# A change to a kernel

A Trainium2 kernel in Tile. Each change is traced through the code before it is run; then its result is given, and at the end why.

## The inputs

From the reference program:

~~~python
D_MODEL = 1024
BATCH = 1
SEQ = 512
DEPTH = 1
MEM_LEN = 256
MLA_HEADS = 8
QK_NOPE = 64
QK_ROPE = 32
V_HEAD = 64
Q_LORA = 256
KV_LORA = 256
ROPE_THETA = 10000.0
Q_BLOCK = 128
S5_GROUP_CH = 16
S5_WIDTH = 512
S5_GROUPS = S5_WIDTH // S5_GROUP_CH
S5_STATE = 64
DT_MIN = 1e-3
DT_MAX = 1e-1
XATTN_HEADS = 4
XATTN_HEAD_DIM = 128
N_EXPERTS = 64
TOP_K = 8
N_EXPERT_GROUPS = 8
TOPK_GROUPS = 4
EXPERT_FF = 256
SHARED_FF = 256
ROUTED_SCALE = 2.5
MOE_BLOCK = 128
LN_EPS = 1e-5
RMS_EPS = 1e-6
DEEPNORM_ALPHA = (2.0 * DEPTH) ** 0.25
DEEPNORM_BETA = (8.0 * DEPTH) ** -0.25
IN_SIZES = (Q_LORA, KV_LORA, QK_ROPE, S5_WIDTH, D_MODEL, D_MODEL)
IN_WIDTH = sum(IN_SIZES)
IN_OFFSETS = tuple(int(v) for v in np.cumsum(IN_SIZES)[:-1])
kernel_name = "hybrid_mla_s5_gated_deepnorm_moe"
_first_inputs = setup_inputs
_narrow_inputs = setup_inputs
~~~

## The kernel

This version passes the check below. Parts that the changes do not touch are left out, as marked.

~~~python
import math
from contextlib import ExitStack
import numpy as np
import concourse.bass as bass
from concourse import mybir
from concourse._compat import with_exitstack
from concourse.masks import make_identity
F32 = mybir.dt.float32
F32R = mybir.dt.float32r
F16 = mybir.dt.float16
BF16 = mybir.dt.bfloat16
I32 = mybir.dt.int32
AF = mybir.ActivationFunctionType
OP = mybir.AluOpType
# ... lines 15 to 17 left out
P = 128
T = 512
NT = T // P
D = 1024
KD = D // P
MEM = 256
NMT = MEM // P
# ... lines 25 to 31 left out
GI = 16
STEP = 4
CHUNKS = T // STEP
XH = 4
NE = 64
NG = 8
# ... lines 38 to 41 left out
RMS_EPS = 1e-6
# ... lines 43 to 45 left out
O_Q = 0
O_KV = 256
O_KR = 512
O_U = 544
# ... lines 50 to 62 left out
def layer(ctx, tc, x, mem, positions, w_in, q_norm_g, kv_norm_g, w_uq, w_ukv, w_mla_o,
# ... lines 64 to 67 left out
    V, S, G, PE = nc.vector, nc.scalar, nc.gpsimd, nc.tensor
    def dump(name, ap):
        if DBG is not None and name in DBG:
            nc.sync.dma_start(DBG[name], ap.bitcast(F32) if ap.dtype == F32R else ap)
    const = ctx.enter_context(tc.tile_pool(name="const", bufs=1))
    ring = ctx.enter_context(tc.tile_pool(name="ring", bufs=1))
    keep = ctx.enter_context(tc.tile_pool(name="keep", bufs=1))
    psum = ctx.enter_context(tc.tile_pool(name="psum", bufs=1, space=PSUM))
    dram = ctx.enter_context(tc.tile_pool(name="scratch", bufs=1, space=DRAM))
    def acc(name):
        return psum.tile([P, 512], F32, tag="acc", bufs=4, name=name)
    def aux(name):
        return psum.tile([P, 512], F32, tag="aux", bufs=2, name=name)
    def trp(name):
        return psum.tile([P, 512], F32, tag="tr", bufs=2, name=name)
    def load(src, name, shape, place=None):
        pool, tag, bufs = place or (ring, "wraw", 2)
        t = pool.tile([P, 2048], F32, tag=tag, bufs=bufs, name=name)
        a, b = shape
# ... lines 87 to 103 stand in the diff
    def project(units, outs, lhs, rhs):
        n = sum(z[0].shape[1] for z in units)
        k0 = 0
        for u in units:
            kn = u[0].shape[1]
            for i, o in enumerate(outs):
                for k in range(kn):
                    lh, ll = lhs(i, k0 + k, u[0][:, k], u[1][:, k])
                    rh, rl = rhs(i, k0 + k, u[0][:, k], u[1][:, k])
                    mm3(o, lh, ll, rh, rl, k0 + k == 0, k0 + k == n - 1)
            k0 += kn
    def cols_of(m):
        return slice(m * P, (m + 1) * P)
    def by_weight(i, k, h, l):
        return h[:, cols_of(i)], l[:, cols_of(i)]
    def whole(i, k, h, l):
        return h, l
    def mm3(o, lh, ll, rh, rl, start, stop):
        PE.matmul(o, lh, rh, start=start, stop=False)
        PE.matmul(o, lh, rl, start=False, stop=False)
        PE.matmul(o, ll, rh, start=False, stop=stop)
    def rsqrt(name, v, eps):
        n = v.shape[1]
        w = const.tile([P, 4, 4], F32, tag="rsq", bufs=4, name=name)
        ve, y, t = w[:, 0, :n], w[:, 1, :n], w[:, 2, :n]
        yi = w[:, 3, :n]
        V.tensor_scalar(ve, v, float(eps), None, OP.add)
        V.tensor_single_scalar(yi.bitcast(I32), ve.bitcast(I32), 1, OP.arith_shift_right)
        V.tensor_scalar(y.bitcast(I32), yi.bitcast(I32), -1.0, float(0x5F3759DF), OP.mult, OP.add)
        for _ in range(3):
            if n == 1:
                V.scalar_tensor_tensor(t, y, ve, y, OP.mult, OP.mult)
            else:
                V.tensor_tensor(t, y, y, OP.mult)
                V.tensor_tensor(t, t, ve, OP.mult)
            V.tensor_scalar(t, t, -0.5, 1.5, OP.mult, OP.add)
            V.tensor_tensor(y, y, t, OP.mult)
        return y
    ident = const.tile([P, P], F32, name="ident")
# ... lines 143 to 147 left out
    G.affine_select(out=causal, in_=causal, compare_op=OP.is_ge, fill=-BIG, base=0,
                    pattern=[[-1, P]], channel_multiplier=1)
# ... lines 150 to 156 left out
    xh = keep.tile([P, KD, T], F32R, tag="big", bufs=2, name="xh")
    xl = keep.tile([P, KD, T], F32R, tag="big", bufs=2, name="xl")
# ... lines 159 to 166 left out
    rows = const.tile([52, P], F32, name="rows")
    r0 = 0
    COL = {}
    for nm, a in (("q", q_norm_g), ("kv", kv_norm_g), ("l1g", ln1_g), ("l1b", ln1_b), ("mg", mem_ln_g),
                  ("mb", mem_ln_b), ("l2g", ln2_g), ("l2b", ln2_b)):
        n = a.shape[1] // P
# ... lines 173 to 175 left out
    tp = trp("rowst")
    PE.transpose(tp[:, :52], rows[:52, :], ident[:52, :52])
    cols = const.tile([P, 52], F32, name="cols")
    V.tensor_copy(cols, tp[:, :52])
    def col(nm, k):
        return cols[:, COL[nm] + k:COL[nm] + k + 1]
# ... lines 182 to 190 stand in the diff
    inv_row = const.tile([1, P], F32, name="inv_row")
    G.memset(inv_row, 0.0)
    inv = np.float32(10000.0) ** (-np.arange(0, ROPE, 2, dtype=np.float32) / np.float32(ROPE))
    for i in range(ROPE // 2):
        G.memset(inv_row[:, 64 + i:P:16], float(inv[i]))
    G.tensor_scalar(inv_row[:, 96:112], inv_row[:, 96:112], -1.0, None, OP.mult)
    trn_row = const.tile([1, P], F32, name="trn_row")
    G.memset(trn_row, 0.0)
    G.memset(trn_row[:, 64:96], 0.25)
    rc = const.tile([P, 2], F32, name="rope_cols")
    tp = trp("ropec")
    PE.transpose(tp[:, 0:1], inv_row, ident[:1, :1])
    PE.transpose(tp[:, 1:2], trn_row, ident[:1, :1])
    V.tensor_copy(rc, tp[:, 0:2])
    def reduce_angle(ang, k, turn):
        V.tensor_scalar(k, ang, 1.0 / TWO_PI, turn, OP.mult, OP.add)
        V.tensor_scalar(k, k, MAGIC, None, OP.add)
        V.tensor_scalar(k, k, MAGIC, None, OP.subtract)
# ... lines 209 to 216 stand in the diff
    V.tensor_scalar(ang[h64], ang[h64], rc[h64, 0:1], None, OP.mult)
    rk = posi.bitcast(F32)
    reduce_angle(ang[h64], rk[h64], rc[h64, 1:2])
    ph = const.tile([P, 1], F32, name="phase")
    V.tensor_scalar(ph, rc[:, 1:2], TWO_PI, None, OP.mult)
    V.tensor_scalar(ang[h64], ang[h64], ph[h64], PI_MAX, OP.add, OP.min)
    V.tensor_scalar(ang[h64], ang[h64], -PI_MAX, None, OP.max)
    S.activation(cs[h64], ang[h64], AF.Sin)
# ... lines 225 to 230 stand in the diff
    ldt = s5.tile([GI, 2], F32, name="ldt")
    G.dma_start(ldt, s5_log_dt[0].rearrange("(a b) -> a b", b=2))
    V.tensor_copy(nat[:, 2, :].rearrange("p (a b) -> p a b", a=2), ldt.unsqueeze(2).to_broadcast([GI, 2, 64]))
    tp = trp("s5p")
    PE.transpose(tp[:, 0:GI], nat[:, 0, :], ident[:GI, :GI])
    PE.transpose(tp[:, GI:2 * GI], nat[:, 1, :], ident[:GI, :GI])
    PE.transpose(tp[:, 2 * GI:3 * GI], nat[:, 2, :], ident[:GI, :GI])
    sp = s5.tile([P, 16, GI], F32, name="sp")
# ... lines 239 to 241 left out
    V.tensor_copy(sp[:, 0:3, :], tp[:, 0:3 * GI].rearrange("p (a b) -> p a b", a=3))
# ... lines 243 to 301 left out
    NI = 8
# ... lines 303 to 325 left out
    for c, src in ((0, s5_c_re), (1, s5_c_im)):
# ... lines 327 to 330 left out
        tp = trp(f"cstT{c}")
        for n in range(4):
            PE.transpose(tp[:, n * P:(n + 1) * P], cn[:, n].rearrange("p a b -> p (a b)"), ident)
        tv = tp.rearrange("p (a b h) -> p a b h", b=2, h=16)
# ... lines 335 to 366 left out
    for Q in range(4):
# ... lines 368 to 377 left out
        pkc = aux(f"pkc{Q}")
# ... lines 379 to 383 left out
        ks = s5.tile([P, QG, 16], F32, tag="ks", bufs=2, name=f"ks{Q}")
        V.tensor_copy(ks, kc)
        for b in range(2):
            r = slice(b * 64, b * 64 + 32)
            dv = dsb.rearrange("p (a b h) -> p a b h", b=2, h=16)[r, qs, b, :]
            t = tmp3[r, :QG * 16].rearrange("p (a b) -> p a b", a=QG)
            V.tensor_tensor(t, dv, dmask[r].unsqueeze(1).to_broadcast([32, QG, 16]), OP.mult)
            V.tensor_tensor(ks[r], ks[r], t, OP.add)
        for b in range(2):
# ... lines 393 to 404 stand in the diff
        for k in range(4):
            gi = 4 * n + k
            PE.transpose(tp[:, k * P:(k + 1) * P], ujs[:, 2 * gi:2 * gi + 2].rearrange("p a b c -> p (a b c)"), ident)
        (S.copy if n % 2 else V.tensor_copy)(U[:, 4 * n:4 * n + 4].rearrange("p a i j -> p a j i"),
                                             tp.rearrange("p (a j i) -> p a j i", a=4, i=NI))
    ys = s5.tile([P, STEP, 2 * GI, 16], F32, tag="uy", name="ys")
    for hf in range(2):
        gs = slice(hf * HG, (hf + 1) * HG)
        vv = s5.tile([P, 2, HG, NI + 1, NJ], F32, tag="vv", name=f"vv{hf}")
        V.memset(vv[:, :, :, 0, :], 0.0)
        for qu in range(2):
            Q = 2 * hf + qu
            for c in range(2):
                pv = aux(f"pv{Q}{c}")
# ... lines 419 to 454 left out
        for qu in range(2):
            Q = 2 * hf + qu
            w = factors(Q, 1, cst, -1, f"om{Q}")
            om = ims[Q].rearrange("p c g (b s h) -> p c g b s h", b=2, h=16)
            for b, r in enumerate(halves):
                for c in range(2):
                    (S.copy if b else G.tensor_copy)(om[r, c, :, b], w[r, c])
            py = aux(f"py{Q}")
            for k in range(QG):
                o = py[:, k * P:(k + 1) * P]
                PE.matmul(o, U[:, Q * QG + k].rearrange("p i j -> p (i j)"), tzs[Q][:, :, :, k, :], start=True, stop=False)
                for c in range(2):
                    PE.matmul(o, vv[:, c, qu * QG + k, 0:NI, :].rearrange("p i j -> p (i j)"),
                              ims[Q][:, c, k, :], start=False, stop=(c == 1))
# ... lines 469 to 496 stand in the diff
    for a, b in ((96, 80), (112, 64), (32, 16), (48, 0)):
        V.tensor_copy(krw[:, :, a:a + 16], krw[:, :, b:b + 16].bitcast(F32))
    pk = aux("pk")
    for k in range(KD):
# ... lines 501 to 507 stand in the diff
    S.copy(kr2[64:96], kr[96:128])
    S.copy(kr2[96:128], kr[64:96])
    V.tensor_tensor(kr[h64], kr[h64], kr2[h64], OP.add)
    dump("kr", kr[h64])
    def gates():
        sg = []
        for i, c0 in enumerate((O_GA, O_GA + 512, O_GB, O_GB + 512)):
            wg = w_cols(c0, f"wg{i}")
            pg = [acc(f"pg{i}{m}") for m in range(4)]
            project(wg, pg, by_weight, lambda m, k, h, l: (xh[:, k, :], xl[:, k, :]))
            for m in range(4):
                g = c2(f"sg{i}{m}")
                S.activation(g, pg[m], AF.Sigmoid)
                sg.append(g)
        return sg
    sg = gates()
    yT = keep.tile([P, 2, 4, T], F32R, tag="big", bufs=2, name="yT")
    for n in range(4):
        tp = trp(f"yT{n}")
        for s in range(STEP):
            PE.transpose(tp[:, s * P:(s + 1) * P], ys[:, s, 8 * n:8 * n + 8, :].rearrange("p g h -> p (g h)"), ident)
        for s in range(STEP):
            src = tp[:, s * P:(s + 1) * P].rearrange("p (i j) -> p i j", i=NI)
            h, l = (yT[:, z, n, :].rearrange("p (j i s) -> p s i j", i=NI, s=STEP)[:, s] for z in range(2))
            split(h, l, src)
    s5k.close()
    dump("yT", yT)
    at_stack = ExitStack()
    att = at_stack.enter_context(tc.tile_pool(name="att", bufs=1))
# ... lines 537 to 542 stand in the diff
        split(uh[:, k, :, 0:96], ul[:, k, :, 0:96], wr[:, k])
        for z in (uh, ul):
            G.tensor_copy(z[:, k, :, 96:112], z[:, k, :, 80:96].bitcast(F32))
            G.tensor_copy(z[:, k, :, 112:128], z[:, k, :, 64:80].bitcast(F32))
    wr = load(w_ukv[0].rearrange("(k p) n -> p k n", p=P), "wukv", (2, 1024)).rearrange("p k (h z c) -> p k h z c", h=HEADS, z=2)
    kvh, kvl = (z.rearrange("p (v k) (h c) -> p v k h c", v=2, h=HEADS) for z in hilo("wukv", (4, 512)))
    for v in range(2):
        for k in range(2):
            split(kvh[:, v, k], kvl[:, v, k], wr[:, k, :, v, :])
    vt = att.tile([P, NT, HEADS * VH], F32, name="vt")
    for t in range(NT):
        pv = acc(f"pvv{t}")
        for k in range(2):
            a, b = (z[:, 1, k].rearrange("p h c -> p (h c)") for z in (kvh, kvl))
            mm3(pv, cT[:, 0, 2 + k, t * P:(t + 1) * P], cT[:, 1, 2 + k, t * P:(t + 1) * P], a, b, k == 0, k == 1)
# ... lines 558 to 583 left out
        S.activation(pr, ps, AF.Exp, bias=st[:, 1:2], scale=scale, accum_out=st[:, 2:3])
        V.reciprocal(st[:, 3:4], st[:, 2:3])
        V.tensor_scalar(pr, pr, st[:, 3:4], None, OP.mult)
    aT = keep.tile([P, 2, 4, T], F32R, tag="big", bufs=2, name="aT")
    heads(0)
    for hp in range(HEADS // 2):
        if hp + 1 < HEADS // 2:
            heads(hp + 1)
        po = aux(f"po{hp}")
        for j in range(2):
            h = 2 * hp + j
            pt = att.tile([P, NT, NT, P], F32, tag="pt", bufs=2, name=f"pt{h}")
            for qb in range(NT):
                n = (qb + 1) * P
                ps = acc(f"ps{h}{qb}")
                PE.matmul(ps[:, :n], qT[h][:, qb * P:(qb + 1) * P], kT[h][:, :n], start=True, stop=False)
                PE.matmul(ps[:, n - P:n], identb, causal, start=False, stop=True)
                pr = att.tile([P, T], F32, tag="pr", bufs=2, name=f"pr{h}{qb}")
                softmax(att, f"sm{h}{qb}", ps[:, :n], n, 96.0 ** -0.5, pr[:, :n])
                tp = trp(f"prT{h}{qb}")
                for kb in range(qb + 1):
                    PE.transpose(tp[:, kb * P:(kb + 1) * P], pr[:, kb * P:(kb + 1) * P], ident)
                (S.copy if qb % 2 else V.tensor_copy)(pt[:, qb, 0:qb + 1, :],
                                                      tp[:, :n].rearrange("p (a b) -> p a b", b=P))
            for kb in range(NT):
                PE.matmul(po[j * 64:j * 64 + 64, kb * P:], vt[:, kb, h * VH:(h + 1) * VH], pt[:, kb:, kb, :],
# ... lines 610 to 620 stand in the diff
        G.dma_start(a, x[0, t * P:(t + 1) * P, :])
        xr.append(a)
    def residual(w_list, kn, lh, ll, name, scale):
        for nh in range(2):
            w = w_list(nh)
            pr = [acc(f"{name}{nh}{t}") for t in range(NT)]
            project(w, pr, lambda t, k, h, l: (lh(k, t), ll(k, t)), whole)
            for t in range(NT):
                V.scalar_tensor_tensor(xr[t][:, nh * 512:(nh + 1) * 512], xr[t][:, nh * 512:(nh + 1) * 512], scale, pr[t],
                                       OP.mult, OP.add)
    def normalize(a, name):
        st = const.tile([P, 2, 6], F32, tag="bn", bufs=4, name=name + "s")
        mv = const.tile([P, 2], F32, tag="mv", bufs=4, name=name + "m")
# ... lines 634 to 638 left out
    def transposed(a, name, g, b, h, l, pool):
        for q in range(2):
            tp = trp(f"{name}T{q}")
            tf = pool.tile([P, 4, P], F32, tag="tf", bufs=2, name=f"{name}f{q}")
            for k in range(4):
                kk = 4 * q + k
                PE.transpose(tp[:, k * P:(k + 1) * P], a[:, kk * P:(kk + 1) * P], ident)
            for k in range(4):
                kk = 4 * q + k
                S.activation(tf[:, k, :], tp[:, k * P:(k + 1) * P], AF.Identity, scale=col(g, kk), bias=col(b, kk))
            V.tensor_copy(h[:, 4 * q:4 * q + 4, :], tf)
            V.tensor_tensor(l[:, 4 * q:4 * q + 4, :], tf, h[:, 4 * q:4 * q + 4, :].bitcast(F32), OP.subtract)
    def affine_rows(g, b, scale, name, pool):
        o = []
        for i, src in enumerate((g, b)):
            t = pool.tile([P, D], F32, tag="gb", bufs=2, name=f"{name}{i}")
            nc.sync.dma_start(t, src[0:1, :].to_broadcast([P, D]))
            if scale != 1.0:
# ... lines 657 to 700 stand in the diff
    for t in range(NT):
        normalize(xr[t], f"ln1_{t}")
        transposed(xr[t], f"x1_{t}", "l1g", "l1b", x1h[:, :, t * P:(t + 1) * P], x1l[:, :, t * P:(t + 1) * P], post)
        G.tensor_tensor(xr[t], xr[t], ga, OP.mult)
        G.tensor_tensor(xr[t], xr[t], ba, OP.add)
    dump("x1h", x1h)
    dump("x1l", x1l)
# ... lines 708 to 714 stand in the diff
    project(w, [z[:, :MEM] for z in pk], by_weight, lambda m, k, h, l: (mmT[:, 0, k, :], mmT[:, 1, k, :]))
    for m in range(XH):
        S.copy(kx[:, m, :], pk[m][:, :MEM])
    w = w_half(w_kv, 512, "wxv")
    pv = [acc(f"pxv{t}") for t in range(NMT)]
    project(w, pv, lambda t, k, h, l: (mmT[:, 0, k, cols_of(t)], mmT[:, 1, k, cols_of(t)]), whole)
    for t in range(NMT):
        S.copy(vx[:, t, :], pv[t])
    w_q = w_xq[0].rearrange("(k p) n -> p k n", p=P)
    w = w_half(w_q, 0, "wxq")
    qx = []
# ... lines 726 to 735 stand in the diff
            tp = trp(f"pxT{m}{tt}")
            ps = acc(f"pxs{m}{tt}")
            for j in range(2):
                t = 2 * tt + j
                PE.matmul(ps[:, j * MEM:(j + 1) * MEM], qx[m][:, t * P:(t + 1) * P], kx[:, m, :], start=True, stop=True)
            for j in range(2):
                t = 2 * tt + j
                pr = post.tile([P, MEM], F32, tag="prx", bufs=2, name=f"prx{m}{t}")
                softmax(post, f"smx{m}{t}", ps[:, j * MEM:(j + 1) * MEM], MEM, 128.0 ** -0.5, pr)
                for b in range(NMT):
                    PE.transpose(tp[:, (2 * b + j) * P:(2 * b + j + 1) * P], pr[:, b * P:(b + 1) * P], ident)
            (S.copy if tt else V.tensor_copy)(pt[:, :, 2 * tt * P:(2 * tt + 2) * P],
                                              tp.rearrange("p (b j) -> p b j", b=NMT))
# ... lines 749 to 758 stand in the diff
        for nh in range(2):
            po = acc(f"pxr{t}{nh}")
            for k in range(XH):
# ... lines 762 to 767 stand in the diff
    ga, ba = affine_rows(ln2_g, ln2_b, 1.0, "ln2", post)
    for t in range(NT):
        normalize(xr[t], f"ln2_{t}")
        transposed(xr[t], f"x2_{t}", "l2g", "l2b", x2h[:, :, t * P:(t + 1) * P], x2l[:, :, t * P:(t + 1) * P], post)
        G.tensor_tensor(xr[t], xr[t], ga, OP.mult)
        G.tensor_tensor(xr[t], xr[t], ba, OP.add)
# ... lines 774 to 797 stand in the diff
                    channel_multiplier=0)
    tri = rt.tile([P, P], BF16, name="tri")
    G.memset(tri, 0.0)
    G.affine_select(out=tri, in_=tri, compare_op=OP.is_ge, fill=1.0, base=0, pattern=[[-1, P]], channel_multiplier=1)
    ones = rt.tile([P, P], BF16, name="ones")
    G.memset(ones, 1.0)
    bias = rt.tile([P, NE], F32, name="bias")
# ... lines 805 to 822 stand in the diff
    V.tensor_tensor(sel, sc, bias.unsqueeze(1).to_broadcast([P, NT, NE]), OP.add)
    dump("sel", sel)
    sg8 = sel.rearrange("p t (g c) -> p (t g) c", c=8)
    two = rt.tile([P, NT * NG, 28], F32, name="two")
    o = 0
    for d in range(1, 8):
        V.tensor_tensor(two[:, :, o:o + 8 - d], sg8[:, :, 0:8 - d], sg8[:, :, d:8], OP.add)
# ... lines 830 to 844 stand in the diff
    gm = r4("gm", NG)
    V.tensor_scalar(gm, grk, 3.5, None, OP.is_lt)
    gneg = r4("gneg", NG)
    V.tensor_scalar(gneg, gm, -1.0, BIG, OP.add, OP.mult)
    gmb = gm.rearrange("p t g -> p (t g)").unsqueeze(2).to_broadcast([P, NT * NG, 8])
    gnb = gneg.rearrange("p t g -> p (t g)").unsqueeze(2).to_broadcast([P, NT * NG, 8])
# ... lines 851 to 877 left out
    V.tensor_tensor(wgt, wgt, wsum.unsqueeze(2).to_broadcast([P, NT, NE]), OP.mult)
    for i in range(3):
        V.tensor_copy(vals[:, :, :, 2 + i], wgt)
        if i < 2:
            V.tensor_tensor(wgt, wgt, vals[:, :, :, 2 + i], OP.subtract)
            V.tensor_scalar(wgt, wgt, 2048.0, None, OP.mult)
    posm = r4("posm")
    V.scalar_tensor_tensor(posm, pp[:, :NT * NE].rearrange("p (t e) -> p t e", t=NT), 1.0, msk, OP.add, OP.mult)
    posh = moe.tile([P, NT, NE], F16, name="posh")
    V.tensor_scalar(posh, posm, -1.0, None, OP.add)
    cmax = rt.tile([P, 1], F32, name="cmax")
    V.tensor_reduce(cmax, pc[:, :NE], AX.X, OP.max)
    over = moe.tile([P, 1], I32, name="over")
# ... lines 891 to 897 stand in the diff
        oh_ = moe.tile([P, NT, P], F16, tag="onehot", bufs=2, name=name)
        V.tensor_tensor(oh_, iota.unsqueeze(1).to_broadcast([P, NT, P]), posn.to_broadcast([P, NT, P]), OP.is_equal)
        return oh_
    def place_of(pi_, j, e):
        oh_ = onehot(None, posh[:, :, e:e + 1], f"oneh{e}")
        for t in range(NT):
            PE.matmul(pi_[:, 5 * j:5 * j + 5], oh_[:, t, :], vals[:, t, e, :], start=(t == 0), stop=(t == NT - 1))
    def placed(pi_, n, io, wo, name):
        pv = pi_[:, 0:5 * n].rearrange("p (e c) -> p e c", c=5)
        f = moe.tile([P, 8, 5], F32, tag="fi", bufs=2, name=name)[:, :n]
        V.tensor_copy(f, pv)
        V.scalar_tensor_tensor(io, f[:, :, 0], float(T), f[:, :, 1], OP.add, OP.add)
        V.scalar_tensor_tensor(wo, f[:, :, 4], 1.0 / 2048, f[:, :, 3], OP.mult, OP.add)
        V.scalar_tensor_tensor(wo, wo, 1.0 / 2048, f[:, :, 2], OP.mult, OP.add)
    BATCH = 8
    pi_ = aux("pidx0")
# ... lines 914 to 930 stand in the diff
    def halves_of(e, z):
        h, l = hilo(f"eg{e}{z}", (4, 512))
        for j in range(2):
            split(h[:, 2 * j:2 * j + 2], l[:, 2 * j:2 * j + 2], raw[e][0][:, 4 * z + 2 * j:4 * z + 2 * j + 2])
        wsp[e, z] = h, l
    def turn(e):
        xg = xgs[e % 3]
        h, l = (moe.tile([P, KD, P], F32R, tag=f"xg{z}", bufs=2, name=f"xg{z}{e}") for z in "hl")
        for z in range(2):
            tp = trp(f"xgT{e}{z}")
            for k in range(4):
                PE.transpose(tp[:, k * P:(k + 1) * P], xg[:, 4 * z + k::KD], ident)
            split(h[:, 4 * z:4 * z + 4, :], l[:, 4 * z:4 * z + 4, :], tp.rearrange("p (a b) -> p a b", a=4))
        xgt[e] = h, l
# ... lines 945 to 956 left out
    def turned(h, name):
        tp = trp(f"hT{name}")
        for k in range(2):
            PE.transpose(tp[:, k * P:(k + 1) * P], h[:, k::2], ident)
        hT_ = moe.tile([P, 2, P], F32, tag="hT", bufs=2, name=f"hT{name}")
        S.copy(hT_, tp[:, 0:2 * P].rearrange("p (a b) -> p a b", a=2))
        return hT_
    def down(hT_, wd, w, ix, name):
        y = moe.tile([P, D], F32, tag="y", bufs=3, name=f"y{name}")
        for nh in range(2):
            po = acc(f"pd{name}{nh}")
            for k in range(2):
                PE.matmul(po, hT_[:, k, :], wd[:, k, nh * 512:(nh + 1) * 512], start=(k == 0), stop=(k == 1))
            o = y[:, nh * 512:(nh + 1) * 512]
            if nh:
                S.activation(o, po, AF.Copy, scale=w)
            else:
                V.tensor_scalar(o, po, w, None, OP.mult)
# ... lines 975 to 993 stand in the diff
        for nh in range(2):
            po = acc(f"psd{t}{nh}")
            for k in range(2):
                mm3(po, hh[:, k, t * P:(t + 1) * P], hl[:, k, t * P:(t + 1) * P], wd[0][:, k, nh * 512:(nh + 1) * 512],
                    wd[1][:, k, nh * 512:(nh + 1) * 512], k == 0, k == 1)
            o = xr[t][:, nh * 512:(nh + 1) * 512]
            V.scalar_tensor_tensor(o, o, ALPHA, po, OP.mult, OP.add)
        G.dma_start(yd[t * P:(t + 1) * P, :], xr[t])
    halves_of(0, 0)
# ... lines 1003 to 1010 stand in the diff
            hts[e - 1] = turned(hs.pop(e - 1), e - 1)
        gate_up(e, 1)
        hs[e] = gated(pgus.pop(e), e)
        if e + 1 < NE:
            halves_of(e + 1, 0)
            turn(e + 1)
        if e:
            down(hts.pop(e - 1), raw.pop(e - 1)[1], ws[:, e - 1:e], idx[:, e - 1:e], e - 1)
        if e + 1 < NE:
            halves_of(e + 1, 1)
        b0, j = e - e % BATCH + BATCH, e % BATCH
        if b0 < NE and j < BATCH // 2:
            if j == 0:
                pi_ = aux(f"pidx{e}")
# ... lines 1025 to 1030 left out
    with tc.For_i(0, n_over, 1) as e:
# ... lines 1032 to 1034 left out
        V.tensor_copy(vcol, vals[:, :, bass.ds(e, 1), :].rearrange("p t o c -> p t (o c)"))
        w_gu = w_exp_gu[0, bass.ds(e, 1)].rearrange("o (p k) n -> p (o k) n", k=KD)
        w_d = w_exp_down[0, bass.ds(e, 1)].rearrange("o (p k) n -> p (o k) n", k=2)
        gu = [load(w_gu[:, 4 * z:4 * z + 4, :], f"og{z}", (4, 512)) for z in range(2)]
        wd = load(w_d, "od", (2, 1024), (ering, "en", 1))
        for b in range(1, NT):
            pb_ = moe.tile([P, NT, 1], F16, tag="pcb", bufs=1, name=f"pcb{b}")
            V.tensor_scalar(pb_[:, :, 0], pcol, float(-P * b), None, OP.add)
            oh_ = onehot(None, pb_, f"oneo{b}")
            po = trp(f"oidx{b}")
            for t in range(NT):
                PE.matmul(po[:, 0:5], oh_[:, t, :], vcol[:, t, :], start=(t == 0), stop=(t == NT - 1))
            ix = moe.tile([P, 1], I32, tag="ixo", bufs=1, name=f"ixo{b}")
# ... lines 1048 to 1054 stand in the diff
                    PE.transpose(tp[:, k * P:(k + 1) * P], xgs[0][:, 4 * z + k::KD], ident)
                S.copy(xgo[:, 4 * z:4 * z + 4, :], tp.rearrange("p (a b) -> p a b", a=4))
            pgu = acc(f"pguo{b}")
# ... lines 1058 to 1064 stand in the diff
        G.tensor_tensor(xr[t], xr[t], ga, OP.mult)
        G.tensor_tensor(xr[t], xr[t], ba, OP.add)
        nc.sync.dma_start(out[0, t * P:(t + 1) * P, :], xr[t])
_INS = ["x", "mem", "positions", "w_in", "q_norm_g", "kv_norm_g", "w_uq", "w_ukv", "w_mla_o", "s5_a_re", "s5_a_im",
        "s5_log_dt", "s5_b_re", "s5_b_im", "s5_c_re", "s5_c_im", "s5_d", "w_s5_glu", "w_out", "ln1_g", "ln1_b",
        "mem_ln_g", "mem_ln_b", "w_xq", "w_xkv", "w_xo", "ln2_g", "ln2_b", "w_router", "router_bias", "w_exp_gu",
        "w_exp_down", "w_sh_gu", "w_sh_down", "ln3_g", "ln3_b"]
def kernel(**inputs):
# ... lines 1073 to 1077 left out
    for name in _INS:
        a = np.ascontiguousarray(inputs[name])
        arrays[f"in_{name}_dram"] = a
        args.append(nc.dram_tensor(f"in_{name}_dram", a.shape, mybir.dt.from_np(a.dtype), kind="ExternalInput").ap())
    args.append(nc.dram_tensor("out_0_dram", (1, T, D), F32, kind="ExternalOutput").ap())
# ... lines 1083 to 1086 left out
~~~

## The check

Each version is built for the chip and then run in the instruction-level simulator with its race detector on. The run must end, and the outputs must be finite and agree with the reference within bounds. A version can fail by a data race, a semaphore race, a deadlock, NaN or inf, wrong values, a read of memory that it has not written, or a refusal by the build. The simulator fills memory that was never written with NaN and refuses most reads of bytes that still belong to an earlier tile. Tile gives a tile its slot at its first write; tiles of one tag take their slots in the order in which the code first writes them, while other ready work may be reordered; a deadlock over slots is found when the kernel is built.

## Change 1, to the kernel above

~~~diff
--- before.py
+++ after.py
@@ -87,17 +87,18 @@
         v = t[:, :a * b].rearrange("p (a b) -> p a b", a=a)
         nc.sync.dma_start(v, src)
         return v
-    def hilo(name, shape, bufs=2):
+    def hilo(name, shape, place=None):
         a, b = shape
-        h = ring.tile([P, 2048], F32R, tag="whi", bufs=bufs, name=name + "h")
-        l = ring.tile([P, 2048], F32R, tag="wlo", bufs=bufs, name=name + "l")
+        pool, bufs = place or (ring, 2)
+        h = pool.tile([P, 2048], F32R, tag="whi", bufs=bufs, name=name + "h")
+        l = pool.tile([P, 2048], F32R, tag="wlo", bufs=bufs, name=name + "l")
         return tuple(z[:, :a * b].rearrange("p (a b) -> p a b", a=a) for z in (h, l))
     def split(h, l, src):
         S.copy(h, src)
         V.tensor_tensor(l, src, h.bitcast(F32), OP.subtract)
-    def weight(src, name, shape):
+    def weight(src, name, shape, place=None):
         r = load(src, name + "r", shape)
-        h, l = hilo(name, shape)
+        h, l = hilo(name, shape, place)
         with tc.high_priority(offset=AHEAD):
             split(h, l, r)
         return h, l
@@ -182,9 +183,9 @@
     w_inv = w_in[0].rearrange("(k p) n -> p k n", p=P)
     def w_cols(c0, name):
         return [weight(w_inv[:, 4 * q:4 * q + 4, c0:c0 + 512], f"{name}{q}", (4, 512)) for q in range(2)]
-    c2_stack = ExitStack()
-    c2p = c2_stack.enter_context(tc.tile_pool(name="c2p", bufs=1))
-    cq_stack = ExitStack()
+    c2_stack, cf_stack, cq_stack = ExitStack(), ExitStack(), ExitStack()
+    c2p = c2_stack.enter_context(tc.tile_pool(name="c2p", bufs=1, side="right"))
+    cfp = cf_stack.enter_context(tc.tile_pool(name="cfp", bufs=1, side="right"))
     mla = cq_stack.enter_context(tc.tile_pool(name="mla", bufs=1))
     def c2(name, dt=F32):
         return c2p.tile([P, T], dt, tag="c2", bufs=17, name=name)
@@ -209,8 +210,8 @@
         for c in (PI_A, PI_B, PI_C):
             V.scalar_tensor_tensor(ang, k, -c, ang, OP.mult, OP.add)
     cs = mla.tile([P, T], F32, name="cs")
-    posi = mla.tile([P, T], I32, tag="m2", bufs=3, name="posi")
-    ang = mla.tile([P, T], F32, tag="m2", bufs=3, name="ang")
+    posi = cfp.tile([P, T], I32, tag="m2", bufs=3, name="posi")
+    ang = cfp.tile([P, T], F32, tag="m2", bufs=3, name="ang")
     h64 = slice(64, 128)
     nc.sync.dma_start(posi[h64], positions[0:1, :].to_broadcast([64, T]))
     V.tensor_copy(ang[h64], posi[h64])
@@ -225,6 +226,34 @@
     dump("cs", cs[h64])
     s5k = ExitStack()
     s5 = s5k.enter_context(tc.tile_pool(name="s5", bufs=1))
+    ujs = s5.tile([P, 2 * GI, STEP, 16], F32, tag="uy", name="ujs")
+    wu = w_cols(O_U, "wu")
+    pu = [acc(f"pu{s}") for s in range(STEP)]
+    project(wu, pu, lambda i, k, h, l: (xh[:, k, i::STEP], xl[:, k, i::STEP]), whole)
+    for s in range(STEP):
+        S.copy(ujs[:, :, STEP - 1 - s, :], pu[s].rearrange("p (g h) -> p g h", h=16))
+    cf = cfp.tile([P, 4, T], F32, name="cf")
+    wq = w_cols(O_Q, "wqkv")
+    ssq = const.tile([P, NT, 2], F32, name="ssq")
+    pls = [acc(f"pl{t}") for t in range(NT)]
+    project(wq, pls, lambda i, k, h, l: (xh[:, k, cols_of(i)], xl[:, k, cols_of(i)]), whole)
+    for t in range(NT):
+        pl = pls[t]
+        c = cfp.tile([P, 512], F32, tag="m2", bufs=3, name=f"lat{t}")
+        for j in range(2):
+            S.activation(c[:, j * 256:(j + 1) * 256], pl[:, j * 256:(j + 1) * 256], AF.Square,
+                         accum_out=ssq[:, t, j:j + 1])
+        ms = const.tile([P, 2], F32, tag="ms", bufs=2, name=f"ms{t}")
+        V.tensor_scalar(ms, ssq[:, t, :], 1.0 / 256, None, OP.mult)
+        rs = rsqrt(f"rms{t}", ms, RMS_EPS)
+        for j in range(2):
+            S.activation(c[:, j * 256:(j + 1) * 256], pl[:, j * 256:(j + 1) * 256], AF.Copy, scale=rs[:, j:j + 1])
+        tp = trp(f"cT{t}")
+        for k in range(4):
+            PE.transpose(tp[:, k * P:(k + 1) * P], c[:, k * P:(k + 1) * P], ident)
+        for k in range(4):
+            g = col("q", k) if k < 2 else col("kv", k - 2)
+            S.activation(cf[:, k, cols_of(t)], tp[:, cols_of(k)], AF.Copy, scale=g)
     nat = s5.tile([P, 4, P], F32, tag="fac", name="nat")[:GI]
     G.dma_start(nat[:, 0, :], s5_a_re[0].rearrange("(a b) p -> a (b p)", b=2))
     G.dma_start(nat[:, 1, :], s5_a_im[0].rearrange("(a b) p -> a (b p)", b=2))
@@ -393,12 +422,6 @@
             for s_ in range(STEP):
                 sh = (STEP - 1 - s_) * 16
                 nc.sync.dma_start(tzs[Q][b * 64 + sh:b * 64 + 64, b, s_], ks[b * 64:b * 64 + 64 - sh])
-    ujs = s5.tile([P, 2 * GI, STEP, 16], F32, tag="uy", name="ujs")
-    wu = w_cols(O_U, "wu")
-    pu = [acc(f"pu{s}") for s in range(STEP)]
-    project(wu, pu, lambda i, k, h, l: (xh[:, k, i::STEP], xl[:, k, i::STEP]), whole)
-    for s in range(STEP):
-        S.copy(ujs[:, :, STEP - 1 - s, :], pu[s].rearrange("p (g h) -> p g h", h=16))
     U = s5.tile([P, GI, NI, NJ], F32, name="U")
     for n in range(4):
         tp = trp(f"uT{n}")
@@ -469,28 +492,6 @@
             g0 = 2 * Q * QG
             S.activation(ys[:, :, g0:g0 + 8, :].rearrange("p s g h -> p g s h"),
                          py.rearrange("p (g s h) -> p g s h", s=STEP, h=16), AF.Gelu_apprx_tanh)
-    cf = mla.tile([P, 4, T], F32, name="cf")
-    wq = w_cols(O_Q, "wqkv")
-    ssq = const.tile([P, NT, 2], F32, name="ssq")
-    pls = [acc(f"pl{t}") for t in range(NT)]
-    project(wq, pls, lambda i, k, h, l: (xh[:, k, cols_of(i)], xl[:, k, cols_of(i)]), whole)
-    for t in range(NT):
-        pl = pls[t]
-        c = mla.tile([P, 512], F32, tag="m2", bufs=3, name=f"lat{t}")
-        for j in range(2):
-            S.activation(c[:, j * 256:(j + 1) * 256], pl[:, j * 256:(j + 1) * 256], AF.Square,
-                         accum_out=ssq[:, t, j:j + 1])
-        ms = const.tile([P, 2], F32, tag="ms", bufs=2, name=f"ms{t}")
-        V.tensor_scalar(ms, ssq[:, t, :], 1.0 / 256, None, OP.mult)
-        rs = rsqrt(f"rms{t}", ms, RMS_EPS)
-        for j in range(2):
-            S.activation(c[:, j * 256:(j + 1) * 256], pl[:, j * 256:(j + 1) * 256], AF.Copy, scale=rs[:, j:j + 1])
-        tp = trp(f"cT{t}")
-        for k in range(4):
-            PE.transpose(tp[:, k * P:(k + 1) * P], c[:, k * P:(k + 1) * P], ident)
-        for k in range(4):
-            g = col("q", k) if k < 2 else col("kv", k - 2)
-            S.activation(cf[:, k, cols_of(t)], tp[:, cols_of(k)], AF.Copy, scale=g)
     krr = load(w_inv[:, :, O_KR:O_KR + ROPE], "krr", (KD, ROPE))
     krw = ring.tile([P, 2048], F32R, tag="whi", bufs=2, name="krw")[:, :KD * P].rearrange("p (a b) -> p a b", a=KD)
     split(krw[:, :, 64:96], krw[:, :, 0:32], krr)
@@ -501,7 +502,7 @@
         PE.matmul(pk, krw[:, k, :], xh[:, k, :], start=(k == 0), stop=False)
         PE.matmul(pk, krw[:, k, :], xl[:, k, :], start=False, stop=(k == KD - 1))
     kr = mla.tile([P, T], F32, name="kr")
-    kr2 = mla.tile([P, T], F32, tag="m2", bufs=3, name="kr2")
+    kr2 = cfp.tile([P, T], F32, tag="m2", bufs=3, name="kr2")
     S.copy(kr[h64], pk[0:64])
     V.tensor_tensor(kr[h64], pk[h64], kr[h64], OP.add)
     V.tensor_tensor(kr[h64], kr[h64], cs[h64], OP.mult)
@@ -537,6 +538,9 @@
     cT = att.tile([P, 2, 4, T], F32R, name="cT")
     for j in range(2):
         split(cT[:, 0, 2 * j:2 * j + 2], cT[:, 1, 2 * j:2 * j + 2], cf[:, 2 * j:2 * j + 2])
+    cf_stack.close()
+    r2_stack = ExitStack()
+    r2 = r2_stack.enter_context(tc.tile_pool(name="ring2", bufs=1, side="right"))
     wr = load(w_uq[0].rearrange("(k p) n -> p k n", p=P), "wuq", (2, 768)).rearrange("p k (h c) -> p k h c", h=HEADS)
     uh, ul = (z.rearrange("p a (h c) -> p a h c", h=HEADS) for z in hilo("wuq", (2, 1024)))
     for k in range(2):
@@ -610,11 +614,30 @@
                           start=(kb == 0), stop=(kb == NT - 1))
         split(aT[:, 0, hp], aT[:, 1, hp], po)
     dump("aT", aT)
+    w_g = w_s5_glu[0].rearrange("(k p) n -> p k n", p=P)
+    for mg in range(2):
+        wg = weight(w_g[:, :, D + mg * 512:D + (mg + 1) * 512], f"wgg{mg}", (4, 512), (r2, 1))
+        for m in range(4):
+            M = 4 * mg + m
+            pg = aux(f"pgl{M}")
+            for k in range(4):
+                mm3(pg, wg[0][:, k, cols_of(m)], wg[1][:, k, cols_of(m)], yT[:, 0, k], yT[:, 1, k], k == 0, k == 3)
+            sgl = att.tile([P, T], F32, tag="sgl", bufs=2, name=f"sgl{M}")
+            S.activation(sgl, pg, AF.Sigmoid)
+            G.tensor_tensor(sg[8 + M], sg[8 + M], sgl, OP.mult)
+        wv = weight(w_g[:, :, mg * 512:(mg + 1) * 512], f"wgv{mg}", (4, 512), (r2, 1))
+        for m in range(4):
+            M = 4 * mg + m
+            pv = aux(f"pval{M}")
+            for k in range(4):
+                mm3(pv, wv[0][:, k, cols_of(m)], wv[1][:, k, cols_of(m)], yT[:, 0, k], yT[:, 1, k], k == 0, k == 3)
+            V.tensor_tensor(sg[8 + M], pv, sg[8 + M], OP.mult)
+    r2_stack.close()
     at_stack.close()
     cq_stack.close()
+    xrp = ctx.enter_context(tc.tile_pool(name="xrp", bufs=1))
     po_stack = ExitStack()
     post = po_stack.enter_context(tc.tile_pool(name="post", bufs=1))
-    xrp = ctx.enter_context(tc.tile_pool(name="xrp", bufs=1, side="right"))
     xr = []
     for t in range(NT):
         a = xrp.tile([P, D], F32, name=f"xr{t}")
@@ -657,44 +680,34 @@
                 G.tensor_scalar(t, t, scale, None, OP.mult)
             o.append(t)
         return o
-    mmT = post.tile([P, 2, KD, MEM], F32R, name="mmT")
+    mmT = post.tile([P, 2, KD, MEM], F32R, tag="mmT", name="mmT")
     for t in range(NMT):
-        a = post.tile([P, D], F32, tag="memt", bufs=1, name=f"mem{t}")
+        a = post.tile([P, D], F32, tag="gb", bufs=2, name=f"mem{t}")
         G.dma_start(a, mem[0, t * P:(t + 1) * P, :])
         normalize(a, f"lnm_{t}")
         transposed(a, f"mm_{t}", "mg", "mb", mmT[:, 0, :, t * P:(t + 1) * P], mmT[:, 1, :, t * P:(t + 1) * P], post)
     w_o = w_mla_o[0].rearrange("(k p) n -> p k n", p=P)
-    w_g = w_s5_glu[0].rearrange("(k p) n -> p k n", p=P)
-    mh, ml = [None] * KD, [None] * KD
+    mh, ml = [], []
     for mg in range(2):
         wa = weight(w_o[:, :, mg * 512:(mg + 1) * 512], f"wo{mg}", (4, 512))
-        wg = weight(w_g[:, :, D + mg * 512:D + (mg + 1) * 512], f"wgg{mg}", (4, 512))
-        pa = [acc(f"pa{mg}{m}") for m in range(4)]
-        project([wa], pa, by_weight, lambda m, k, h, l: (aT[:, 0, k], aT[:, 1, k]))
-        for m in range(4):
-            ga = sg[4 * mg + m]
-            V.tensor_tensor(ga, pa[m], ga, OP.mult)
-        pg = [acc(f"pgl{mg}{m}") for m in range(4)]
-        project([wg], pg, by_weight, lambda m, k, h, l: (yT[:, 0, k], yT[:, 1, k]))
-        for m in range(4):
-            gb = sg[8 + 4 * mg + m]
-            sgl = post.tile([P, T], F32, tag="sgl", bufs=2, name=f"sgl{mg}{m}")
-            S.activation(sgl, pg[m], AF.Sigmoid)
-            G.tensor_tensor(gb, gb, sgl, OP.mult)
-        wv = weight(w_g[:, :, mg * 512:(mg + 1) * 512], f"wgv{mg}", (4, 512))
-        pv = [acc(f"pval{mg}{m}") for m in range(4)]
-        project([wv], pv, by_weight, lambda m, k, h, l: (yT[:, 0, k], yT[:, 1, k]))
         for m in range(4):
             M = 4 * mg + m
-            ga, gb = sg[M], sg[8 + M]
-            V.tensor_tensor(gb, pv[m], gb, OP.mult)
-            V.tensor_tensor(ga, ga, gb, OP.add)
-            mh[M], ml[M] = c2(f"mh{M}", F32R), c2(f"ml{M}", F32R)
-            split(mh[M], ml[M], ga)
+            pa = acc(f"pa{M}")
+            for k in range(4):
+                mm3(pa, wa[0][:, k, cols_of(m)], wa[1][:, k, cols_of(m)], aT[:, 0, k], aT[:, 1, k], k == 0, k == 3)
+            ga = sg[M]
+            V.tensor_tensor(ga, pa, ga, OP.mult)
+            V.tensor_tensor(ga, ga, sg[8 + M], OP.add)
+            h, l = c2(f"mh{M}", F32R), c2(f"ml{M}", F32R)
+            split(h, l, ga)
+            mh.append(h)
+            ml.append(l)
     w_ov = w_out[0].rearrange("(k p) n -> p k n", p=P)
     residual(lambda nh: [weight(w_ov[:, 4 * q:4 * q + 4, nh * 512:(nh + 1) * 512], f"wout{nh}{q}", (4, 512))
                          for q in range(2)], KD,
              lambda k, t: mh[k][:, t * P:(t + 1) * P], lambda k, t: ml[k][:, t * P:(t + 1) * P], "pout", ALPHA)
+    c2_stack.close()
+    ering = ctx.enter_context(tc.tile_pool(name="ering", bufs=1, side="right"))
     x1h = keep.tile([P, KD, T], F32R, tag="big", bufs=2, name="x1h")
     x1l = keep.tile([P, KD, T], F32R, tag="big", bufs=2, name="x1l")
     ga, ba = affine_rows(ln1_g, ln1_b, ALPHA, "ln1", post)
@@ -708,7 +721,7 @@
     w_kv = w_xkv[0].rearrange("(k p) n -> p k n", p=P)
     def w_half(src, n0, name):
         return [weight(src[:, 4 * q:4 * q + 4, n0:n0 + 512], f"{name}{q}", (4, 512)) for q in range(2)]
-    kx = post.tile([P, XH, MEM], F32, name="kx")
+    kx = post.tile([P, XH, MEM], F32, tag="kx", name="kx")
     vx = post.tile([P, NMT, 512], F32, name="vx")
     w = w_half(w_kv, 0, "wxk")
     pk = [acc(f"pxk{m}") for m in range(XH)]
@@ -726,10 +739,11 @@
     pq = [acc(f"pxq{m}") for m in range(XH)]
     project(w, pq, by_weight, lambda m, k, h, l: (x1h[:, k, :], x1l[:, k, :]))
     for m in range(XH):
-        a = c2(f"qx{m}")
+        a = post.tile([P, T], F32, tag="qx", bufs=4, name=f"qx{m}")
         S.copy(a, pq[m])
         qx.append(a)
-    oh, ol = [], []
+    ohl = post.tile([P, 2, XH, T], F32R, tag="mmT", name="ohl")
+    oh, ol = ([ohl[:, z, m] for m in range(XH)] for z in range(2))
     for m in range(XH):
         pt = post.tile([P, NMT, T], F32, tag="ptx", bufs=2, name=f"ptx{m}")
         for tt in range(2):
@@ -749,10 +763,7 @@
         po = aux(f"pxo{m}")
         for b in range(NMT):
             PE.matmul(po, vx[:, b, m * P:(m + 1) * P], pt[:, b, :], start=(b == 0), stop=(b == NMT - 1))
-        a, b = c2(f"oh{m}", F32R), c2(f"ol{m}", F32R)
-        split(a, b, po)
-        oh.append(a)
-        ol.append(b)
+        split(oh[m], ol[m], po)
     w_x = w_xo[0].rearrange("(k p) n -> p k n", p=P)
     wx = [weight(w_x[:, :, nh * 512:(nh + 1) * 512], f"wxo{nh}", (4, 512)) for nh in range(2)]
     for t in range(NT):
@@ -762,6 +773,10 @@
                 mm3(po, oh[k][:, cols_of(t)], ol[k][:, cols_of(t)], wx[nh][0][:, k], wx[nh][1][:, k], k == 0, k == XH - 1)
             o = xr[t][:, nh * 512:(nh + 1) * 512]
             V.tensor_tensor(o, o, po, OP.add)
+    wrr = post.tile([P, KD, NE], F32, tag="tf", bufs=2, name="wrr")
+    G.dma_start(wrr, w_router[0].rearrange("(k p) e -> p k e", p=P))
+    wrt = post.tile([P, KD, P], F32R, tag="kx", name="wrt")
+    split(wrt[:, :, 0:NE], wrt[:, :, NE:2 * NE], wrr)
     x2h = keep.tile([P, KD, T], F32R, tag="big", bufs=2, name="x2h")
     x2l = keep.tile([P, KD, T], F32R, tag="big", bufs=2, name="x2l")
     x2d = dram.tile([T, D], F32, name="x2d")
@@ -774,24 +789,10 @@
         nc.sync.dma_start(x2d[t * P:(t + 1) * P, :], xr[t])
     dump("x2h", x2h)
     dump("x2l", x2l)
-    po_stack.close()
-    c2_stack.close()
-    moe = ctx.enter_context(tc.tile_pool(name="moe", bufs=1))
     sel_stack = ExitStack()
     rt = sel_stack.enter_context(tc.tile_pool(name="rt", bufs=1, side="right"))
     def r4(name, n=NE, dt=F32):
         return rt.tile([P, NT, n], dt, name=name)
-    xgs = []
-    for i in range(3):
-        a = moe.tile([P, D], F32, name=f"xg{i}")
-        G.memset(a, 0.0)
-        xgs.append(a)
-    iota = moe.tile([P, P], F16, name="iota")
-    G.iota(iota, [[1, P]], base=0, channel_multiplier=0, allow_small_or_imprecise_dtypes=True)
-    vals = moe.tile([P, NT, NE, 5], F16, name="vals")
-    G.iota(vals[:, :, :, 0], [[0, NT], [0, NE]], base=0, channel_multiplier=1, allow_small_or_imprecise_dtypes=True)
-    for t in range(NT):
-        G.memset(vals[:, t, :, 1], float(P * t - T))
     low = rt.tile([P, NG, NG], F32, name="low")
     G.memset(low, 1.0)
     G.affine_select(out=low, in_=low, compare_op=OP.is_gt, fill=0.0, base=0, pattern=[[1, NG], [-1, NG]],
@@ -805,18 +806,28 @@
     G.dma_start(bias, router_bias[0:1, :].to_broadcast([P, NE]))
     ii = rt.tile([P, NE], F32, name="ii")
     V.tensor_tensor(ii, ident[:, 0:64], ident[:, 64:128], OP.add)
-    wrr = load(w_router[0].rearrange("(k p) e -> p k e", p=P), "wrr", (KD, NE))
-    wrt = ring.tile([P, 2048], F32R, tag="whi", bufs=2, name="wrt")[:, :KD * P].rearrange("p (a b) -> p a b", a=KD)
-    split(wrt[:, :, 0:NE], wrt[:, :, NE:2 * NE], wrr)
     ps = acc("plog")
     for k in range(KD):
         PE.matmul(ps, wrt[:, k, :], x2h[:, k, :], start=(k == 0), stop=False)
         PE.matmul(ps, wrt[:, k, :], x2l[:, k, :], start=False, stop=(k == KD - 1))
-    lg = rt.tile([P, T], F32, name="lg")
+    lg = post.tile([P, T], F32, tag="tf", bufs=2, name="lg")
     S.copy(lg, ps)
     ps = acc("plogT")
     for t in range(NT):
         PE.matmul(ps[:, t * NE:(t + 1) * NE], lg[:, t * P:(t + 1) * P], ii, start=True, stop=True)
+    po_stack.close()
+    moe = ctx.enter_context(tc.tile_pool(name="moe", bufs=1))
+    xgs = []
+    for i in range(3):
+        a = moe.tile([P, D], F32, name=f"xg{i}")
+        G.memset(a, 0.0)
+        xgs.append(a)
+    iota = moe.tile([P, P], F16, name="iota")
+    G.iota(iota, [[1, P]], base=0, channel_multiplier=0, allow_small_or_imprecise_dtypes=True)
+    vals = moe.tile([P, NT, NE, 5], F16, name="vals")
+    G.iota(vals[:, :, :, 0], [[0, NT], [0, NE]], base=0, channel_multiplier=1, allow_small_or_imprecise_dtypes=True)
+    for t in range(NT):
+        G.memset(vals[:, t, :, 1], float(P * t - T))
     sc = r4("sc")
     S.activation(sc, ps[:, :NT * NE].rearrange("p (t e) -> p t e", t=NT), AF.Sigmoid)
     sel = r4("sel")
@@ -830,15 +841,13 @@
         o += 8 - d
     gsc = r4("gsc", NG)
     V.tensor_reduce(gsc.rearrange("p t g -> p (t g)"), two, AX.X, OP.max)
-    before = rt.tile([P, NT * NG, NG], F32, name="before")
-    tie = rt.tile([P, NT * NG, NG], F32, name="tie")
+    before, tie = two[:, :, 0:NG], two[:, :, NG:2 * NG]
     for t in range(NT):
         oth = gsc[:, t:t + 1, :].to_broadcast([P, NG, NG])
         own = gsc[:, t, :].unsqueeze(2).to_broadcast([P, NG, NG])
         V.tensor_tensor(before[:, t * NG:(t + 1) * NG], oth, own, OP.is_gt)
         V.tensor_tensor(tie[:, t * NG:(t + 1) * NG], oth, own, OP.is_equal)
-    tv = tie.rearrange("p (t a) b -> p t a b", t=NT)
-    V.tensor_tensor(tv, tv, low.unsqueeze(1).to_broadcast([P, NT, NG, NG]), OP.mult)
+        V.tensor_tensor(tie[:, t * NG:(t + 1) * NG], tie[:, t * NG:(t + 1) * NG], low, OP.mult)
     V.tensor_tensor(before, before, tie, OP.add)
     grk = r4("grk", NG)
     V.tensor_reduce(grk.rearrange("p t g -> p (t g)"), before, AX.X, OP.add)
@@ -891,7 +900,19 @@
     V.tensor_scalar(over, cmax, P + 0.5, float(NE), OP.is_gt, OP.mult)
     n_over = nc.values_load(over[0:1, 0:1], min_val=0, max_val=NE)
     sel_stack.close()
-    ering = ctx.enter_context(tc.tile_pool(name="ering", bufs=1, side="right"))
+    wide = [(ering, "ew", 2)] * 2 + [(keep, "big", 2)] * 2
+    narrow = [(ering, "en", 1)] + [(ring, "wraw", 2)] * 2
+    raw, wsp, xgt, hts, pgus, scat = {}, {}, {}, {}, {}, []
+    def fetch(e):
+        pool, tag, bufs = wide[e % 4]
+        g = pool.tile([P, KD, 512], F32R if tag == "big" else F32, tag=tag, bufs=bufs, name=f"eg{e}")
+        g = g.bitcast(F32) if tag == "big" else g
+        w_gu = w_exp_gu[0, e].rearrange("(p k) n -> p k n", k=KD)
+        for z in range(2):
+            nc.sync.dma_start(g[:, 4 * z:4 * z + 4], w_gu[:, 4 * z:4 * z + 4, :])
+        raw[e] = g, load(w_exp_down[0, e].rearrange("(p k) n -> p k n", k=2), f"ed{e}", (2, 1024), narrow[e % 3])
+    for e in range(3):
+        fetch(e)
     idx = moe.tile([P, NE], I32, name="idx")
     ws = moe.tile([P, NE], F32, name="ws")
     def onehot(o, posn, name):
@@ -914,17 +935,6 @@
     for e in range(BATCH):
         place_of(pi_, e, e)
     placed(pi_, BATCH, idx[:, 0:BATCH], ws[:, 0:BATCH], "fi0")
-    wide = [(keep, "big", 2)] * 2 + [(ering, "ew", 1)]
-    narrow = [(ring, "wraw", 2)] * 2 + [(ering, "en", 1)]
-    raw, wsp, xgt, hts, pgus, scat = {}, {}, {}, {}, {}, []
-    def fetch(e):
-        pool, tag, bufs = wide[(e + 2) % 3]
-        g = pool.tile([P, KD, 512], F32R if tag == "big" else F32, tag=tag, bufs=bufs, name=f"eg{e}")
-        g = g.bitcast(F32) if tag == "big" else g
-        w_gu = w_exp_gu[0, e].rearrange("(p k) n -> p k n", k=KD)
-        for z in range(2):
-            nc.sync.dma_start(g[:, 4 * z:4 * z + 4], w_gu[:, 4 * z:4 * z + 4, :])
-        raw[e] = g, load(w_exp_down[0, e].rearrange("(p k) n -> p k n", k=2), f"ed{e}", (2, 1024), narrow[(e + 2) % 3])
     def gather(xg, ix):
         G.indirect_dma_start(out=xg, out_offset=None, in_=x2d[:, :],
                              in_offset=bass.IndirectOffsetOnAxis(ap=ix, axis=0), bounds_check=T - 1, oob_is_err=False)
@@ -975,19 +985,20 @@
         G.indirect_dma_start(out=yd[:, :], out_offset=bass.IndirectOffsetOnAxis(ap=ix, axis=0),
                              in_=y, in_offset=None, bounds_check=T - 1, oob_is_err=False, compute_op=OP.add)
     hs = {}
-    for e in range(2):
-        fetch(e)
+    for e in range(3):
         gather(xgs[e], idx[:, e:e + 1])
     yd = dram.tile([T, D], F32, name="yd")
     w_s = w_sh_gu[0].rearrange("(k p) n -> p k n", p=P)
     w = w_half(w_s, 0, "wsgu")
-    hT = moe.tile([P, 2, T], F32, name="shT")
+    hT = moe.tile([P, 2, T], F32, tag="y", bufs=3, name="shT")
     pg = [acc(f"psg{m}") for m in range(4)]
-    project(w, pg, by_weight, lambda m, k, h, l: (x2h[:, k, :], x2l[:, k, :]))
+    for z in range(2):
+        zs = slice(z * 256, (z + 1) * 256)
+        project(w, [a[:, zs] for a in pg], by_weight, lambda m, k, h, l: (x2h[:, k, zs], x2l[:, k, zs]))
     for m in range(2):
         S.activation(hT[:, m, :], pg[m], AF.Silu)
         V.tensor_tensor(hT[:, m, :], pg[2 + m], hT[:, m, :], OP.mult)
-    hh, hl = (moe.tile([P, 2, T], F32R, name=f"sh{z}") for z in "hl")
+    hh, hl = hilo("sh", (2, T))
     split(hh, hl, hT)
     wd = weight(w_sh_down[0].rearrange("(k p) n -> p k n", p=P), "wsd", (2, 1024))
     for t in range(NT):
@@ -1003,8 +1014,9 @@
     turn(0)
     halves_of(0, 1)
     for e in range(NE):
-        if e + 2 < NE:
-            fetch(e + 2)
+        if e + 3 < NE:
+            fetch(e + 3)
+        if 0 < e < NE - 2:
             gather(xgs[(e + 2) % 3], idx[:, e + 2:e + 3])
         gate_up(e, 0)
         if e:
@@ -1048,7 +1060,7 @@
             wo = moe.tile([P, 1], F32, tag="wso", bufs=1, name=f"wso{b}")
             placed(po, 1, ix, wo, f"fo{b}")
             gather(xgs[0], ix)
-            xgo = moe.tile([P, KD, P], F32, tag="xgo", bufs=1, name=f"xgo{b}")
+            xgo = moe.tile([P, KD, P], F32, tag="y", bufs=3, name=f"xgo{b}")
             for z in range(2):
                 tp = trp(f"xgo{b}{z}")
                 for k in range(4):
@@ -1058,7 +1070,9 @@
             for k in range(KD):
                 PE.matmul(pgu, xgo[:, k, :], gu[k // 4][:, k % 4, :], start=(k == 0), stop=(k == KD - 1))
             down(turned(gated(pgu, f"o{b}"), f"o{b}"), wd, wo, ix, f"o{b}")
-    ga, ba = affine_rows(ln3_g, ln3_b, 1.0, "ln3", moe)
+    ga, ba = xgs[0:2]
+    G.dma_start(ga, ln3_g[0:1, :].to_broadcast([P, D]))
+    G.dma_start(ba, ln3_b[0:1, :].to_broadcast([P, D]))
     for t in range(NT):
         nc.sync.dma_start(xr[t], yd[t * P:(t + 1) * P, :])
         normalize(xr[t], f"ln3_{t}")
~~~

### Trace

1. The diff, hunk by hunk.
 - `hilo`/`weight`: optional `place`, a (pool, bufs) pair; tags `whi`, `wlo`.
 - `c2p` and the new `cfp` go to the right side; `posi`, `ang`, `lat`, `kr2` (tag `m2`, 3 slots) and `cf` move to `cfp`.
 - The `ujs`/`pu` projection and the latent block `cf` move ahead of the S5 constants.
 - `cf_stack` closes after `cT`; `r2` opens on the right.
 - The GLU products move into the attention phase on `aux`; `sgl` goes to `att`. `xrp` goes to the left.
 - `mem` uses tag `gb`; `mh`/`ml` are built per M; `c2_stack` closes early; `ering` opens there.
 - `qx` goes to `post`; `ohl` shares tag `mmT`; `wrt` shares `kx`; `wrr` and `lg` share `tf`.
 - `moe` opens after the router logits; `before`/`tie` become views of `two`.
 - `fetch` moves up with new `wide`/`narrow` lists and runs for 3 experts before the shared expert. The shared expert uses tag `y`, `hilo("sh", ...)` and two column halves.
 - The loop prefetches `e + 3`; `xgo` uses `y`; `ln3` rows land in `xgs[0:2]`.

2. Pool nesting. Right side: `c2p`, `cfp`; `cf_stack.close()` takes the top; `r2` opens and closes; `c2_stack.close()`; `ering`; `rt`; `sel_stack.close()`. Left side: `mla`, `s5` closed, `att` closed, `mla` closed, `xrp`, `post` closed, `moe`. Each printed close removes the top of its side. The last `cfp` reader is `split(cT..., cf...)`, just before its close. The order closes.

3. Do `ujs` and `ys` still fit the one slot of `uy`? Both are 2*16*4*16*4 = 8192 bytes. `ujs` is written first and last read by `PE.transpose(... ujs[:, 2 * gi:2 * gi + 2] ...)`; `ys` is first written by the later Gelu. Printed lines show no third `uy` tile, and left-out lines cannot be judged. The latent block reads `xh`, `cols` and `ident`, all defined above it. In `m2` the order is `posi`, `ang`, `lat0`..`lat3`, `kr2`; each earlier tile's readers stand before the tile that needs its slot.

4. GLU. `(r2, 1)` gives one `whi` and one `wlo`: `wgg0`, `wgv0`, `wgg1`, `wgv1` in turn, each used up by its four M before the next is needed. `pgl` and `pval` are evacuated by S and V, legal for PSUM; G reads only `sg` and `sgl` in SBUF. For each M the product lands in `sg[8 + M]` before `V.tensor_tensor(ga, ga, sg[8 + M], OP.add)`.

5. The 17 slots of `c2`: 16 hold `sg`. For M=0, `mh0` takes the free one; `ml0` needs another while `sg[0]` is still its source. `sg[8]` was last read by the add, so it is free. For M=1, `sg[0]` is free after `split`, and `sg[9]` follows. M=7 goes the same way. Closed.

6. Shared `post` tags. `mmT` is 2*8*256*4 = 16384 bytes and `ohl` 2*4*512*4 = 16384; `mmT` is last read by the `pxv` projection, before the first `split(oh[m], ...)`. `kx` is 4096 bytes and so is `wrt`; its last reader is the `pxs` matmuls. `wrr`, `lg` and `tf` are 2048 bytes each. `wrr` is consumed by its split before the eight `x2` tiles pass; `lg` follows them. All closed.

7. Router. `before, tie = two[:, :, 0:NG], two[:, :, NG:2 * NG]` is overwritten only after `V.tensor_reduce(gsc..., two, ...)`. The eight-column views do not overlap. The mask by `low` is now per `t`, with [P, 8, 8] shapes on all sides. The value is unchanged.

8. Shared expert's halves. `project` runs once on columns 0:256 and once on 256:512 of the same four banks. The second `start` clears the bank's bits, as the Trainium skill's PSUM page says, but the first group has by then had its last matmul, and data is not cleared. So the sums stay right.

9. `fetch`'s slots. `wide = [(ering, "ew", 2)] * 2 + [(keep, "big", 2)] * 2`: experts 0 and 1 take `ew`, expert 2 takes `big`. `narrow = [(ering, "en", 1)] + [(ring, "wraw", 2)] * 2` with index `e % 3`: `ed0` takes `en`, `ed1` takes `wraw`, `ed2` takes `wraw`. Tag `wraw` of `ring` has 2 slots. In the version before, `for e in range(2)` with index `(e + 2) % 3` put `ed0` in `en` and `ed1` in `wraw`, leaving one slot to the loads behind it.

10. Who takes `wraw` next? `w = w_half(w_s, 0, "wsgu")` calls `weight`, which calls `load(src, name + "r", shape)` with no place, so `(ring, "wraw", 2)`. The `place` added to `weight` reaches only `hilo`. First-write order of `wraw` is thus `ed1`, `ed2`, `wsgu0r`, `wsgu1r`, `wsdr`, and so on. `wsgu0r` needs `ed1` or `ed2` to be released.

11. When are they released? The only reader is `down(hts.pop(e - 1), raw.pop(e - 1)[1], ...)`: `ed1` in trip e=2, `ed2` in trip e=3. Could `down(1)` be pulled ahead of the shared expert, since other ready work may be reordered? It needs `hts[1]`, from `hs[1]`, from `gate_up(1, ...)`. The body of `gate_up` is left out, but `halves_of` stores `wsp[e, z] = h, l` from `hilo(f"eg{e}{z}", ...)`, and the only other weights of expert 1 are `raw[1]`.

12. Does `gate_up(1)` depend on `wsgu`? `hilo` gives `whi`/`wlo` of `ring`, 2 slots each. Their first-write order is `wsgu0`, `wsgu1`, `sh`, `wsd`, `eg00`, `eg01`, `eg10`, `eg11`. By the tag rule `eg10` cannot get its slot before `wsgu0h`, and `wsgu0h` is written by `split(h, l, r)` from `wsgu0r`. The `high_priority` on that split does not help, because its source has no slot.
 - Cycle: `wsgu0r` waits for the release of `ed1`; that waits for `down(1)`; that for `gate_up(1)`; that for `eg10`; that for `wsgu0h`; that for `wsgu0r`. Using `ed2` instead leads through `down(2)` to the same place.
 - If `gate_up` were to read `raw` directly for its products, `halves_of` would have no purpose; it is the only printed producer of `wsp`.

13. Could `ed2` fail to take its slot first? `eg2` goes to `big`, whose two slots hold `x2h` and `x2l`, read last by the shared expert's `project`. If the load of `ed2` stays behind `eg2` on the sync queue, it waits for that projection, which waits for `wsgu0r`, which may not precede `ed2` in `wraw`. If it goes ahead, step 12 applies. Both schedules are stuck.

14. Remaining places. `sh` takes a `ring` pair after `wsgu`, and `wsd` the next; without the cycle these would turn over. `shT` and `xgo` are 4096 bytes, equal to `y`. Gathers: three at the start cover 0..2, then `0 < e < NE - 2` covers 3..63. `xgs[0:2]` are rewritten by DMA after the last use of both in the loop, an ordering Tile derives. Totals of space cannot be formed from the printed lines.

15. Weighing. No certain value fault or bad operand was found. Space could refuse the build, but nothing printed shows it. The slot cycle in `wraw` and `whi` needs no data and exists on every schedule, because both slots are given to `ed1` and `ed2` before the shared expert's weights are loaded. It is expected to be reported while the kernel is built, as a deadlock.

Verdict before the run: it deadlocks (chance of passing: 4 in 100).

### Result

The version deadlocked.

~~~text
DeadlockException: Deadlock detected!
Tile ed3_4955 (needed by I-4956, InstDMACopy from kernel.py::88) is waiting for a slot of tag 'en' of pool 'ering' (bufs=1); all of that tag's slots are held by ed0_4555.
Tile eg4_5026 (needed by I-5027, InstDMACopy from kernel.py::912) is waiting for a slot of tag 'ew' of pool 'ering' (bufs=2); all of that tag's slots are held by eg0_4552, eg1_4557.
Tile wsgu0r_4633 (needed by I-4634, InstDMACopy from kernel.py::88) is waiting for a slot of tag 'wraw' of pool 'ring' (bufs=2); all of that tag's slots are held by ed1_4560, ed2_4565.
Tile eg2_4562 (needed by I-4563, InstDMACopy from kernel.py::912) is waiting for a slot of tag 'big' of pool 'keep' (bufs=2); all of that tag's slots are held by x2h_4200, x2l_4201.
If the tiles on a line above must be live at the same time, raise bufs= for their tag or give some of them another tag.
  line 1097, in kernel: with tile.TileContext(nc) as tc:
~~~

## Trying a fix

Steps 9 to 13 found it: `wsgu0r_4633` waits for `wraw`, held by `ed1_4560` and `ed2_4565`; `eg2_4562` waits for `x2h_4200` and `x2l_4201`. The repair delays only expert 2's fetch behind the shared expert's loads, leaving them one `wraw` slot and adding no memory.

~~~diff
--- before.py
+++ after.py
@@ -912,5 +912,5 @@
             nc.sync.dma_start(g[:, 4 * z:4 * z + 4], w_gu[:, 4 * z:4 * z + 4, :])
         raw[e] = g, load(w_exp_down[0, e].rearrange("(p k) n -> p k n", k=2), f"ed{e}", (2, 1024), narrow[e % 3])
-    for e in range(3):
+    for e in range(2):
         fetch(e)
     idx = moe.tile([P, NE], I32, name="idx")
@@ -1002,4 +1002,5 @@
     split(hh, hl, hT)
     wd = weight(w_sh_down[0].rearrange("(k p) n -> p k n", p=P), "wsd", (2, 1024))
+    fetch(2)
     for t in range(NT):
         for nh in range(2):
~~~

The `wraw` order becomes `ed1`, `wsgu0r`, `wsgu1r`, `wsdr`, `ed2`; each middle tile is freed by its split. `eg2` follows the last readers of `x2h` and `x2l`. In the loop `ed3` waits only for `down(0)` and `ed4` for `down(1)`, neither of which needs a later fetch. Tile sizes are unchanged. The remaining risk is a later fault that the deadlock hid. Chance of passing: 83 in 100.

The patched version passed the check.

The pass confirms that with `fetch(2)` behind `wsd` no slot cycle is left, and that the hunks together satisfy the check; it proves no hunk alone, and the patched version was not run on a chip. The patch cures the fault. It gives up the early load of expert 2, including the possible start of `ed2` before the shared expert; the three-deep prefetch in the loop stays. Loading the shared expert's weights before all three fetches is another place to mend.

## Why change 1 failed

The tiles that hold all the slots of a tag must include one whose release needs no later load of that tag. A single tile may be held across loads that its own release needs, as `ed1` is in the patched version, as long as another slot turns over. This follows from the rule that tiles of one tag are first written in code order. Before the change, two early fetches put one tile in `en` and one in `wraw`, so the shared expert's loads could turn over in the other slot.

On a chip. The build stops while the instructions are being ordered, so no program exists and nothing reaches a chip.

The trace in hindsight. Steps 10 to 12 decided it. Step 12 rested on the left-out body of `gate_up`; its `whi` link is not named by the message. Step 13 left two orders open; the message shows `ed2` holding its slot while `eg2` still waits for `big`, so `ed2` did go ahead. The patched version settles step 14's doubt about space: it keeps every pool and tile size of the failing version, and they fit. It also keeps the two-half projection of step 8.

To carry over. When prefetches into a shared tag are moved ahead of other loads, list that tag's first writes in code order and check that the loads between can turn over: at least one slot must become free without anything that waits behind it in the same tag.
